# A change to a kernel

A Trainium2 kernel in raw Bass. Each change is traced through the code before it is run; then its result is given, and at the end why.

## The inputs

From the reference program:

~~~python
D_MODEL = 1024
BATCH = 1
SEQ = 512
DEPTH = 2
EPS = 1e-6
D_FF = 2816
CONV_WIDTH = 4
D_RG = D_MODEL // 2
RG_BLOCKS = 8
RG_C = 8.0
ML_HEADS = 4
D_ML = D_MODEL // 2
ML_HEAD_DIM = D_ML // ML_HEADS
ML_CHUNK = 128
D_AB_IN = 2 * D_RG + 4 * D_ML + 2 * ML_HEADS
NSA_HEADS = 16
NSA_GROUPS = 4
NSA_HEAD_DIM = 64
NSA_KV = NSA_GROUPS * NSA_HEAD_DIM
NSA_WIDTH = NSA_HEADS * NSA_HEAD_DIM
CMP_BLOCK = 32
CMP_STRIDE = 16
CMP_HIDDEN = 256
SEL_BLOCK = 64
SEL_TOPN = 8
WINDOW = 256
NSA_QBLOCK = 64
NSA_BRANCHES = 3
D_NSA_IN = NSA_WIDTH + 6 * NSA_KV + NSA_BRANCHES * NSA_HEADS
FORCED_SCORE = 1e6
N_EVEN = (DEPTH + 1) // 2
N_ODD = DEPTH // 2
GRID_W = 64
QBLOCK = 128
NORM_EPS = 1e-6
ROPE_THETA = 10000.0
NEG_INF = -1e30
MLA_HEADS = 8
MLA_Q_RANK = 384
MLA_KV_RANK = 256
MLA_NOPE = 64
MLA_ROPE = 32
MLA_V = 64
DIL_PAIRS = ((128, 1), (512, 4), (2048, 16))
DIL_HALF = 64
DIL_SLOTS = 4
DIL_GROUPS = len(DIL_PAIRS)
DIL_HEADS = DIL_SLOTS * DIL_GROUPS
DIL_HEAD_DIM = 64
def setup_inputs(seed=0):
    out = dict(first_inputs(seed))
    for name, value in second_inputs(seed + 1).items():
        if name != "x":
            out[name + "_2"] = value
    return out
def setup_inputs(seed=0):
    import zlib
    import numpy as np
    out = dict(_drawn_inputs(seed))
    spreads = {}
    factors = {'rg_b_r': 8.0,
     'rg_b_i': 8.0,
     'ml_conv_b': 6.174,
     'ml_b_i': 200.0,
     'nsa_pe_k': 8.0,
     'nsa_k_b1': 8.0,
     'nsa_v_b1': 7.851,
     'nsa_b_gate': 4.164,
     'mix_norm_ab_2': 7.399,
     'mla_q_norm_2': 8.0,
     'mla_kv_norm_2': 8.0,
     'mix_norm_c_2': 8.0,
     'gqa_q_norm_2': 8.0,
     'gqa_k_norm_2': 8.0,
     'ffn_norm_2': 2.8,
     'final_norm_2': 22.935}
    for name, (base, spread) in spreads.items():
        noise = np.random.default_rng([zlib.crc32(name.encode()), seed]).standard_normal(out[name].shape)
        drawn = base * np.exp(spread * noise) if base else spread * noise
        out[name] = __import__('jax').numpy.asarray(drawn.astype(out[name].dtype))
    for name, factor in factors.items():
        out[name] = (out[name] * factor).astype(out[name].dtype)
    return out
~~~

## The kernel

This version passes the check below. Parts that the changes do not touch are left out, as marked.

~~~python
from contextlib import ExitStack, contextmanager
import numpy as np
import concourse.bass as bass
from concourse import mybir
F32 = mybir.dt.float32
F32R = mybir.dt.float32r
ARENA = 26800
ACT = mybir.ActivationFunctionType
ALU = mybir.AluOpType
AX = mybir.AxisListType.X
ds = bass.ds
P = 128
T = 512
D = 1024
KD = D // P
D_FF = 2816
KF = D_FF // P
# ... lines 18 to 86 left out
    at, out = 0, {}
# ... lines 88 to 105 left out
def lay_out(i):
# ... lines 107 to 114 left out
    ab = i["ab_w_in"][0]
# ... lines 116 to 118 left out
    rg, ml = [], []
# ... lines 120 to 157 left out
    gq, gkv = i["gqa_w_q_2"][0], i["gqa_w_kv_2"][0]
# ... lines 159 to 186 left out
        self.count, self.loop = 0, None
    def mark(self, what=None):
        self.count += self.by
        if what is not None:
            assert (self.name, what) not in self.seen, what
            self.seen[self.name, what] = (self.count, self.loop)
        return self.by
    def per(self, loop):
        return self.known.get((self.name, "per", loop), (1, 1))
    def at(self, what, it, loop, back):
        assert not self.known or (self.name, what) in self.known, (self.name, what)
        count, within = self.known.get((self.name, what), (1, None))
        if within is None:
            return self.lead + count
        per, trips = self.per(within)
        if it is None or within != loop:
            return self.lead + count + per * (trips - 1)
        return it * per + (self.lead + count - back * per)
class Engine:
    def __init__(self, eng, own, counts, more=()):
        self.eng, self.own, self.counts = eng, own, counts
        self.raised = ([own] if own else []) + list(more)
        self.it = self.loop_tag = None
        self.chunk = 0
    def mark(self, what=None):
        return self.own.mark(what)
    def now(self):
        if self.it is None:
            return self.own.lead + self.own.count
        return self.it * self.own.per(self.loop_tag)[0] + (self.own.lead + self.own.count)
    def at(self, who, what, back=0):
        return self.counts[who].at(what, self.it, self.loop_tag, back)
# ... lines 219 to 225 left out
    def used(self):
        self.chunk += 1
        return self.own.mark(("chunk", self.chunk - 1))
    @contextmanager
    def loop(self, trips, tag):
        base = {c.name: c.count for c in self.raised}
        with self.eng.Fori(0, trips) as it:
            self.it, self.loop_tag = it, tag
            for c in self.raised:
                c.loop = tag
            yield it
        for c in self.raised:
            per = c.count - base[c.name]
            c.seen[c.name, "per", tag] = (per, trips)
            c.count = base[c.name] + per * trips
            c.loop = None
        self.it = self.loop_tag = None
def build(nc, arrays, columns_at, tables_at, out, marks, stages=None):
    seen = {}
    with ExitStack() as ctx:
# ... lines 246 to 252 left out
        with ExitStack() as room:
            xn = room.enter_context(nc.sbuf_tensor("xn", [P, KD * T], F32))[:, :].rearrange("p (k t) -> p k t", k=KD)
            arena = room.enter_context(nc.sbuf_tensor("arena", [P, ARENA], F32))
# ... lines 256 to 262 left out
        work = room.enter_context(nc.sbuf_tensor("work", [P, 4 * T], F32))[:, :].rearrange("p (k t) -> p k t", k=4)
        psum = ctx.enter_context(nc.psum_tensor("psum", [P, 8, T], F32))
        bank = lambda b: psum[:, b, :]
        def col(name, a=0, n=None):
            at, width = columns_at[name]
            return colbuf[:, at + a:at + a + (width - a if n is None else n)]
        def tab(name, a=0, n=None):
            stage = next(s for s, names in TABLES.items() if name in names)
            at, width = tables_at[stage][0][name]
            return tabbuf[stage][:, at + a:at + a + (width - a if n is None else n)]
        def dyn_col(name, it, step, a=0, n=1):
# ... lines 274 to 276 left out
        tensor_done, scalar_done, vector_done = sem("tensor_done"), sem("scalar_done"), sem("vector_done")
# ... lines 278 to 280 left out
        unit_hi, unit_ready, unit_used, silu_ready, hidden_ready, x_updated = (
# ... lines 282 to 304 left out
        def product(out, w, rhs, n, width=P, at=0, wait=None):
            for k in range(n):
                if wait is not None:
                    wait(k)
                ins = nc.tensor.matmul(out, w[:, at + k * width:at + (k + 1) * width], rhs[k],
                                       start=k == 0, stop=k == n - 1)
            return ins
        def normed(pe, tag):
            return lambda k: pe.eng.wait_ge(vector_done, pe.at("vector", (tag, "normed", k)))
        xn_tiles = [xn[:, k, :] for k in range(KD)]
# ... lines 315 to 339 left out
        def norm_scalar(act, tag, src, dst, n, ready, after=None):
            tiled = tag == "m2" and "n1" in todo
            if not tiled:
                act.eng.wait_ge(*ready)
            if after is None:
                for k in range(n):
                    if tiled:
                        act.eng.wait_ge(vector_done, act.at("vector", ("n1", "normed", k)))
                    nc.scalar.activation(dst[k], src[k], ACT.Square).then_inc(scalar_done, act.mark((tag, "square", k)))
            root(act, tag)
        def norm_tensor(pe, tag, dst, n, b=0, after=None):
            if after is not None:
                pe.eng.wait_ge(summed, KD * after)
                ins = nc.tensor.matmul(bank(b), ones, rstd[:, :], start=True, stop=True)
            else:
                for k in range(n):
                    pe.eng.wait_ge(scalar_done, pe.at("scalar", (tag, "square", k)))
                    ins = nc.tensor.matmul(bank(b), ones, dst[k], start=k == 0, stop=k == n - 1)
            ins.then_inc(tensor_done, pe.mark((tag, "sum")))
        def mean(dve, tag, b, n):
            dve.eng.wait_ge(tensor_done, dve.at("tensor", (tag, "sum")))
            dve.eng.wait_ge(vector_done, dve.now())
            nc.vector.tensor_scalar(rstd[:, :], bank(b), 1.0 / n, EPS, ALU.mult, ALU.add).then_inc(vector_done, dve.mark())
            dve.eng.wait_ge(vector_done, dve.now())
            nc.vector.reciprocal(rstd[:, :], rstd[:, :]).then_inc(vector_done, dve.mark((tag, "mean")))
        def norm_vector(dve, tag, src, dst, n, gain, b=0):
            mean(dve, tag, b, n * P)
            dve.eng.wait_ge(vector_done, dve.now())
            dve.eng.wait_ge(scalar_done, dve.at("scalar", (tag, "rstd")))
            for k in range(n):
                nc.vector.scalar_tensor_tensor(dst[k], src[k], gain(k), rstd[:, :], ALU.mult, ALU.mult).then_inc(vector_done, dve.mark((tag, "normed", k)))
        def square_tile(act, no, it, j, buf, updated):
            act.eng.wait_ge(*updated)
            nc.scalar.activation(buf, x[:, ds(it * 2 + j, 1), :].rearrange("p a t -> p (a t)"), ACT.Square).then_inc(squared, 1)
# ... lines 374 to 377 left out
        def sum_tile(dve, no, it, j, buf):
# ... lines 379 to 381 left out
            nc.vector.tensor_tensor(rstd[:, :], rstd[:, :], buf, ALU.add).then_inc(summed, 1)
# ... lines 383 to 395 left out
        def ffn_sync(sp, tag, n, after_mixer):
# ... lines 397 to 402 left out
            with sp.eng.Fori(0, KF // 2) as it:
                for j in range(2):
                    sp.eng.wait_ge(unit_ready, it * 4 + (UNITS * n + 2 * j + 2))
                    sp.eng.dma_start(ring[:, ffn_slot(sp, j), 0:2 * unit_size(True)],
                                     arrays["gate_up"][ds(it * 2 + (KF * n + j), 1)].rearrange("a p n -> (a p) n")).then_inc(slot_loaded[ffn_slot(sp, j)], 16)
# ... lines 408 to 415 left out
        def split_product(out, b, hi, lo, tiles, start, stop, wait=None):
            for m, k in enumerate(tiles):
                if wait is not None:
                    wait(k)
# ... lines 420 to 424 left out
        def ffn_tensor(pe, tag, n):
            def normed(k):
                pe.eng.wait_ge(vector_done, pe.at("vector", (tag, "x_lo", k)))
            if after_of[tag] is not None:
                norm_tensor(pe, tag, None, KD, b=7, after=after_of[tag])
            else:
                for k in range(KD):
                    pe.eng.wait_ge(scalar_done, pe.at("scalar", (tag, "square", k)))
                    nc.tensor.matmul(bank(7), ones, work[:, k % 4, :], start=k == 0, stop=k == KD - 1).then_inc(
                        tensor_done, pe.mark((tag, "sum") if k == KD - 1 else (tag, "square used", k)))
            with pe.eng.Fori(0, KF // 2) as it:
                for j in range(2):
                    pe.eng.wait_ge(hidden_ready, it * 2 + (KF * n + j + 1))
                    pe.eng.wait_ge(unit_ready, it * 4 + (UNITS * n + 2 * j + 5))
# ... lines 439 to 450 stand in the diff
        def ffn_scalar(act, tag, n, ready):
            act.eng.wait_ge(*ready)
            for k in range(KD if after_of[tag] is None else 0):
                if k >= 4:
                    act.eng.wait_ge(tensor_done, act.at("tensor", (tag, "square used", k - 4)))
                nc.scalar.activation(work[:, k % 4, :], x[:, k, :], ACT.Square).then_inc(scalar_done, act.mark((tag, "square", k)))
# ... lines 457 to 465 left out
            def up_step(h, j, last=False):
                ahead = split_hi(*place_of(h, j, 1), up=not last)
                next(ahead)
                act.eng.wait_ge(unit_used, h * 4 + (UNITS * n + 2 * j + 3))
                act.eng.wait_ge(hidden_ready, h * 2 + (KF * n + j + 1))
                nc.scalar.activation(work[:, j, :], bank(2 * j), ACT.Silu).then_inc(silu_ready, 1)
# ... lines 472 to 478 stand in the diff
            for k in range(KD):
                act.eng.wait_ge(vector_done, act.at("vector", (tag, "y", k)))
                nc.scalar.copy(x_hi[:, k, :], work[:, k % 4, :]).then_inc(scalar_done, act.mark((tag, "x_hi", k)))
            with act.eng.Fori(0, KF // 2 - 1) as it:
                for j in range(2):
                    up_step(it, j)
            up_step(KF // 2 - 1, 0)
            up_step(KF // 2 - 1, 1, last=True)
            with act.eng.Fori(0, KD // 2 - 1) as it:
                for j in range(2):
                    for _ in split_hi(*place_of(it + KF // 2, j, 1), up=False):
                        pass
                    square_down(it, j)
            for _ in split_hi(KF // 2 + KD // 2 - 1, 1, up=False):
# ... lines 493 to 496 left out
        def ffn_vector(dve, tag, n, gain, scale):
# ... lines 498 to 503 left out
            def up_step(h, j, last=False):
                split_lo(*place_of(h, j, 1), up=not last)
                dve.eng.wait_ge(silu_ready, h * 2 + (KF * n + j + 1))
                dve.eng.wait_ge(unit_used, h * 4 + (UNITS * n + 2 * j + 4))
                dve.eng.wait_ge(hidden_ready, h * 2 + (KF * n + j + 1))
                prod = work[:, 2 + j, :]
                tile = lambda t: (t[:, ds(h * 2 + j, 1), :]).rearrange("p a t -> p (a t)")
                nc.vector.tensor_tensor(prod, work[:, j, :], bank(2 * j + 1), ALU.mult).then_inc(vector_done, dve.mark())
# ... lines 512 to 514 left out
                nc.vector.tensor_tensor(tile(hid_lo), prod, tile(hid_hi).bitcast(F32), ALU.subtract).then_inc(hidden_ready, 1)
            def down_step(h, j, last=False):
# ... lines 517 to 520 left out
                nc.vector.scalar_tensor_tensor(tile, bank(4 + j), scale, tile, ALU.mult, ALU.add).then_inc(x_updated, 1)
# ... lines 522 to 525 left out
            for k in range(KD + 1):
                if k < KD:
                    if k >= 4:
                        dve.eng.wait_ge(vector_done, dve.at("vector", (tag, "x_lo", k - 4)))
                    nc.vector.scalar_tensor_tensor(work[:, k % 4, :], x[:, k, :], col("gains", gain * KD + k, 1), rstd[:, :],
                                                   ALU.mult, ALU.mult).then_inc(vector_done, dve.mark((tag, "y", k)))
                if k >= 1:
                    dve.eng.wait_ge(scalar_done, dve.at("scalar", (tag, "x_hi", k - 1)))
                    dve.eng.wait_ge(vector_done, dve.at("vector", (tag, "y", k - 1)))
                    nc.vector.tensor_tensor(x_lo[:, k - 1, :], work[:, (k - 1) % 4, :], x_hi[:, k - 1, :].bitcast(F32),
                                            ALU.subtract).then_inc(vector_done, dve.mark((tag, "x_lo", k - 1)))
            with dve.loop(KF // 2 - 1, (tag, "up")) as it:
                for j in range(2):
                    up_step(it, j)
            up_step(KF // 2 - 1, 0)
            up_step(KF // 2 - 1, 1, last=True)
# ... lines 542 to 545 left out
            down_step(KD // 2 - 1, 0)
            down_step(KD // 2 - 1, 1, last=True)
            dve.chunk += UNITS // 2
        def out_sync(sp, tag, name, n):
            with sp.loop(KD // 2, (tag, "out")) as it:
# ... lines 551 to 567 stand in the diff
            sum_start(dve)
            with dve.loop(KD // 2, (tag, "out")) as it:
# ... lines 570 to 576 stand in the diff
        def end_tensor(pe, ready):
            pe.eng.wait_ge(vector_done, pe.at("vector", ready))
            for i in range(4):
                for h in range(2):
                    for k in range(4):
                        ins = nc.tensor.transpose(bank(2 * i + h)[:, P * k:P * (k + 1)],
                                                  xn[:, 4 * h + k, P * i:P * (i + 1)], ident)
# ... lines 584 to 599 left out
        ab_mixed_tiles = [ab_mixed[:, k, :] for k in (0, 1, 2, 3, 5, 6, 7, 8)]
# ... lines 601 to 612 left out
        ml = carve(12, T)
# ... lines 614 to 628 left out
        def ab_tensor(pe):
            norm_tensor(pe, "ab", xn_tiles, KD, after=after_of["ab"])
            pe.eng.wait_ge(slot_loaded[pe.slot()], pe.chunk_loaded())
            w = ring[:, pe.slot(), :]
            product(bank(1)[0:36, :], w, xn_tiles, KD, width=36, wait=normed(pe, "ab")).then_inc(tensor_done, pe.used())
            with pe.loop(4, "rg"):
                pe.eng.wait_ge(slot_loaded[pe.slot()], pe.chunk_loaded())
                product(bank(4), ring[:, pe.slot(), :], xn_tiles, KD).then_inc(tensor_done, pe.used())
                pe.eng.wait_ge(slot_loaded[pe.slot()], pe.chunk_loaded())
                w = ring[:, pe.slot(), :]
                pe.eng.wait_ge(scalar_done, pe.at("scalar", "rg gelu", back=1))
                product(bank(5), w, xn_tiles, KD).then_inc(tensor_done, pe.mark("rg ga"))
                pe.eng.wait_ge(scalar_done, pe.at("scalar", "rg ig", back=1))
                pe.eng.wait_ge(vector_done, pe.at("vector", "rg conv"))
                nc.tensor.matmul(bank(6), w[:, 1024:1152], rgt("conv"), start=True, stop=True).then_inc(tensor_done, pe.mark("rg r"))
                nc.tensor.matmul(bank(7), w[:, 1152:1280], rgt("conv"), start=True, stop=True).then_inc(tensor_done, pe.used())
# ... lines 645 to 651 left out
            with pe.loop(4, "ml") as it:
                pe.eng.wait_ge(slot_loaded[pe.slot()], pe.chunk_loaded())
                w = ring[:, pe.slot(), :]
                product(bank(0), w, xn_tiles, KD).then_inc(tensor_done, pe.mark("ml q"))
                product(bank(1), w, xn_tiles, KD, at=1024).then_inc(tensor_done, pe.used())
                pe.eng.wait_ge(vector_done, pe.at("vector", "ml begin"))
                pe.eng.wait_ge(scalar_done, pe.at("scalar", "ml sq", back=1))
# ... lines 659 to 667 left out
                pe.eng.wait_ge(scalar_done, pe.at("scalar", "ml o", back=1))
                product(bank(3), w, xn_tiles, KD, at=1024).then_inc(tensor_done, pe.used())
                pe.eng.wait_ge(vector_done, pe.at("vector", "ml h", back=1))
                nc.tensor.matmul(bank(4), ones[0:4, :], spread[0:4, 0, ds(it, 1), :].rearrange("p a t -> p (a t)"), start=True, stop=False)
                nc.tensor.matmul(bank(4), ident, tab("future"), start=False, stop=True).then_inc(tensor_done, pe.mark("ml M"))
# ... lines 673 to 696 left out
                for c in range(NC_):
                    at = slice(c * CH, (c + 1) * CH)
                    ins = nc.tensor.matmul(bank(7)[:, at], ones, mlt("P")[:, at], start=True, stop=c == 0)
                    if c:
                        ins = nc.tensor.matmul(bank(7)[:, at], state[:, c - 1, P:2 * P], mlt("qs")[:, at], start=False, stop=True)
# ... lines 702 to 709 stand in the diff
            nc.scalar.activation(lamx(1), lamx(0), ACT.Exp, scale=-1.0).then_inc(scalar_done, act.mark("rg exp lam"))
            act.eng.wait_ge(vector_done, act.at("vector", "ml |f|"))
            nc.scalar.activation(row("t0"), row("af"), ACT.Exp, scale=-1.0).then_inc(scalar_done, act.mark())
            act.eng.wait_ge(scalar_done, act.now())
            nc.scalar.activation(row("t1"), row("t0"), ACT.Ln, bias=1.0).then_inc(scalar_done, act.mark("ml ln"))
# ... lines 715 to 718 left out
            with act.loop(4, "rg") as it:
                act.eng.wait_ge(tensor_done, act.at("tensor", "rg ga"))
                act.eng.wait_ge(vector_done, act.at("vector", "rg mixed", back=1))
# ... lines 722 to 734 left out
            with act.loop(4, "ml") as it:
# ... lines 736 to 740 left out
                act.eng.wait_ge(vector_done, act.at("vector", "ml mixed"))
# ... lines 742 to 754 left out
        def conv4(dve, out, src, taps, bias):
            nc.vector.tensor_scalar(out, src, taps(3), bias, ALU.mult, ALU.add).then_inc(vector_done, dve.mark())
# ... lines 757 to 763 left out
        def ab_vector(dve):
            norm_vector(dve, "ab", x_tiles, xn_tiles, KD, model_norm(1))
# ... lines 766 to 770 left out
            nc.vector.tensor_scalar(lamx(2), lamx(1), 2.0, None, ALU.add).then_inc(vector_done, dve.mark())
# ... lines 772 to 780 left out
            for n in (15, 13, 11, 9, 7, 5, 3):
                nc.vector.scalar_tensor_tensor(lamx(5), lamx(5), 1.0 / n, lamx(4), ALU.add, ALU.mult).then_inc(vector_done, dve.mark())
                dve.eng.wait_ge(vector_done, dve.now())
            nc.vector.scalar_tensor_tensor(lamx(5), lamx(5), 1.0, lamx(3), ALU.add, ALU.mult).then_inc(vector_done, dve.mark())
# ... lines 785 to 787 left out
            nc.vector.scalar_tensor_tensor(lamx(7), lamx(5), 2.0, lamx(6), ALU.mult, ALU.add).then_inc(vector_done, dve.mark())
# ... lines 789 to 792 left out
            nc.vector.tensor_scalar(row("li"), bank(1)[0:4, :], col("ml_bi")[0:4, :], None, ALU.add).then_inc(vector_done, dve.mark())
            nc.vector.tensor_scalar(row("f"), bank(1)[32:36, :], col("ml_bf")[32:36, :], None, ALU.add).then_inc(vector_done, dve.mark())
# ... lines 795 to 806 left out
            for c in range(NC_):
# ... lines 808 to 810 left out
                nc.vector.tensor_tensor(row("m", c * CH, CH), row("M", c * CH, CH), row("b", c * CH, CH), ALU.add).then_inc(vector_done, dve.mark())
                nc.vector.tensor_scalar(row("t0", c * CH, CH), row("M", c * CH, CH), -1.0, m0, ALU.mult, ALU.add).then_inc(vector_done, dve.mark())
# ... lines 813 to 815 left out
            for a, n in enumerate(("M", "sc", "em")):
                for h in range(4):
                    nc.vector.tensor_scalar(spread[0:4, a, h, :], row(n), tab("sel4", h, 1)[0:4, :], None, ALU.mult).then_inc(vector_done, dve.mark())
            with dve.loop(4, "rg") as it:
# ... lines 820 to 824 left out
                nc.vector.scalar_tensor_tensor(rgt("w"), rgt("v"), 1.0, rgt("t"), ALU.add, ALU.mult).then_inc(vector_done, dve.mark())
# ... lines 826 to 833 left out
                nc.vector.tensor_tensor_scan(rgt("h"), rgt("a"), rgt("w"), 0.0, ALU.mult, ALU.add).then_inc(vector_done, dve.mark())
# ... lines 835 to 891 left out
        MIXERS["ab"] = {"sync": ab_sync, "tensor": ab_tensor, "scalar": ab_scalar, "vector": ab_vector}
# ... lines 893 to 908 left out
        def att_tensor(pe, tag, steps, buf):
            p, pT, _ = buf
            turned = psum[:, 4:6, :].rearrange("p b t -> p (b t)")
            last = len(steps) - 1
# ... lines 913 to 940 left out
        def att_scalar(act, tag, steps, buf, mixed):
            p, pT, stats = buf
            last = len(steps) - 1
# ... lines 944 to 971 left out
        def att_vector(dve, tag, steps, buf):
            p, _, stats = buf
            last = len(steps) - 1
# ... lines 975 to 1024 left out
        def ns_steps(it=None):
# ... lines 1026 to 1060 left out
        def nsa_tensor(pe):
# ... lines 1062 to 1121 left out
            pe.eng.wait_ge(scalar_done, pe.at("scalar", ("nsa", "mixed", 1)))
# ... lines 1123 to 1148 left out
        def nsa_vector(dve):
# ... lines 1150 to 1152 left out
            nc.vector.tensor_tensor(ns_b1, bank(2)[:, 0:4], col("nsa_b1"), ALU.add).then_inc(vector_done, dve.mark("nsa b1"))
# ... lines 1154 to 1178 left out
        lat = carve(6, T)
        lat_n = carve(5, T)
        m2_t = carve(2, T)
        mla_q, mla_k = carve(2, T), carve(2, T)
# ... lines 1183 to 1188 left out
        MLA_SCALE = float(96) ** -0.5
# ... lines 1190 to 1216 left out
        def m2_sync(sp):
            load(sp, arrays["mla_z"][0], 3072)
            load(sp, arrays["mla_z"][1][:, 0:2816], 2816)
            with sp.loop(4, "mla") as it:
                sp.first = sp.chunk
                load(sp, arrays["mla_q"][ds(it, 1)].rearrange("a p n -> (a p) n"), 576, 2)
                load(sp, arrays["mla_kv"][ds(it, 1)].rearrange("a p n -> (a p) n"), 512, 2)
            with sp.loop(2, "dil") as it:
# ... lines 1225 to 1229 left out
            out_sync(sp, "m2", "ab2_out", 6)
        lat_q = [lat[:, k, :] for k in range(3)]
        lat_kv = [lat[:, 3 + k, :] for k in range(2)]
        lat_qn = [lat_n[:, k, :] for k in range(3)]
        lat_kvn = [lat_n[:, 3 + k, :] for k in range(2)]
        def m2_tensor(pe):
            norm_tensor(pe, "m2", xn_tiles, KD, after=after_of["m2"])
            pe.eng.wait_ge(slot_loaded[pe.slot()], pe.chunk_loaded())
            w = ring[:, pe.slot(), :]
            for j in range(3):
                ins = product(bank(j), w, xn_tiles, KD, at=1024 * j, wait=normed(pe, "m2") if j == 0 else None)
                if j < 2:
                    ins.then_inc(tensor_done, pe.mark(("m2 z", j)))
# ... lines 1243 to 1257 stand in the diff
                pe.eng.wait_ge(slot_loaded[pe.slot()], pe.chunk_loaded())
                w = ring[:, pe.slot(), :]
                product(bank(0)[0:96, :], w, lat_qn, 3, width=96).then_inc(tensor_done, pe.mark(("mla q", 0)))
# ... lines 1261 to 1276 stand in the diff
            pe.eng.wait_ge(scalar_done, pe.at("scalar", ("mla", "mixed", 0)))
            steps = dil_steps()
            with pe.loop(2, "dil"):
                pe.eng.wait_ge(scalar_done, pe.at("scalar", ("dil", "mixed", 0), back=1))
                for n in range(2):
                    pe.eng.wait_ge(slot_loaded[pe.slot()], pe.chunk_loaded())
                    w = ring[:, pe.slot(), :]
                    for j in range(3):
                        ins = product(bank(3 * n + j), w, xn_tiles, KD, at=1024 * j)
                        if j < 2:
                            ins.then_inc(tensor_done, pe.mark(("dil qk", 3 * n + j)))
                    ins.then_inc(tensor_done, pe.used())
                pe.eng.wait_ge(slot_loaded[pe.slot()], pe.chunk_loaded())
                w = ring[:, pe.slot(), :]
                for c in range(4):
                    for k in range(KD):
                        ins = nc.tensor.matmul(bank(6 + c // 2)[:, 256 * (c % 2):256 * (c % 2) + 256], by_class(xn[:, k, :])[:, c, :],
                                               w[:, 256 * k:256 * (k + 1)], start=k == 0, stop=k == KD - 1)
                ins.then_inc(tensor_done, pe.used())
# ... lines 1296 to 1298 left out
                for c in range(4):
                    for k in range(KD):
                        ins = nc.tensor.matmul(bank(0)[:, P * c:P * (c + 1)], by_class(xn[:, k, :])[:, c, :],
                                               w[:, P * k:P * (k + 1)], start=k == 0, stop=k == KD - 1)
                ins.then_inc(tensor_done, pe.used())
# ... lines 1304 to 1306 left out
            pe.eng.wait_ge(scalar_done, pe.at("scalar", ("dil", "mixed", 0)))
            out_tensor(pe, "m2", m2_mixed_tiles, 6)
        def m2_scalar(act, ready):
            def mla_mixed(group):
                return m2_mixed[:, ds(act.it, 1), :].rearrange("p a t -> p (a t)")
# ... lines 1312 to 1322 stand in the diff
                nc.scalar.copy(m2_t[0:96, 1, :], bank(1)[0:96, :]).then_inc(scalar_done, act.mark(("mla raw", 1)))
                for h in range(2):
                    act.eng.wait_ge(tensor_done, act.at("tensor", ("mla k", h)))
                    nc.scalar.copy(mla_k[0:64, h, :], bank(2 + h)[0:64, :]).then_inc(scalar_done, act.mark(("mla k", h)))
                att_scalar(act, "mla", steps, m2_buf, mla_mixed)
            steps = dil_steps()
            with act.loop(2, "dil"):
# ... lines 1330 to 1336 left out
            act.chunk += 8
            out_scalar(act, "m2")
        def m2_vector(dve):
            norm_vector(dve, "m2", x_tiles, xn_tiles, KD, model_norm(7))
            first = dve.chunk
# ... lines 1342 to 1363 stand in the diff
                dve.eng.wait_ge(tensor_done, dve.at("tensor", ("chunk", first + 3)))
                nc.vector.tensor_copy(mla_v[:, :, :], bank(4).rearrange("p (i n) -> p i n", i=4)).then_inc(vector_done, dve.mark(("mla q", 1)))
                att_vector(dve, "mla", steps, m2_buf)
            steps = dil_steps()
            for s in range(2):
                nc.vector.memset(dil_q[64 - 64 * s:128 - 64 * s, s, :, :], 0.0).then_inc(vector_done, dve.mark())
            with dve.loop(2, "dil"):
# ... lines 1371 to 1380 left out
            out_vector(dve, "m2")
        MIXERS["m2"] = {"sync": m2_sync, "tensor": m2_tensor, "scalar": m2_scalar, "vector": m2_vector}
# ... lines 1383 to 1392 left out
        def gqa_steps(it=None):
# ... lines 1394 to 1412 left out
        def gqa_tensor(pe):
            def raw(tag):
                for j in range(2):
                    pe.eng.wait_ge(slot_loaded[pe.slot()], pe.chunk_loaded())
                    product(bank(j), ring[:, pe.slot(), :], xn_tiles, KD).then_inc(tensor_done, pe.used())
            def sums(tag, before, back=0):
                for j in range(2):
                    pe.eng.wait_ge(scalar_done, pe.at("scalar", (before, "square", j), back=back))
                    nc.tensor.matmul(bank(4 + j), tab("ones64"), gq_sq[:, j, :], start=True, stop=True).then_inc(tensor_done, pe.mark((tag, "sum", j)))
            def rotate(tag):
                for j in range(2):
                    pe.eng.wait_ge(vector_done, pe.at("vector", (tag, "normed", j)))
                    nc.tensor.matmul(bank(2 + j), tab("gqa_rot"), gq_n[:, j, :], start=True, stop=True).then_inc(tensor_done, pe.mark((tag, "rot", j)))
# ... lines 1426 to 1428 left out
            product(bank(0), w, xn_tiles, KD, wait=normed(pe, "gqa x")).then_inc(tensor_done, pe.mark("gqa k"))
            product(bank(1), w, xn_tiles, KD, at=1024).then_inc(tensor_done, pe.used())
# ... lines 1431 to 1437 left out
            ins.then_inc(tensor_done, pe.used())
# ... lines 1439 to 1443 left out
            with pe.loop(3, "gqa") as it:
# ... lines 1445 to 1448 left out
                pe.eng.wait_ge(scalar_done, pe.at("scalar", ("gqa", "mixed", 1), back=1))
# ... lines 1450 to 1453 left out
            pe.eng.wait_ge(scalar_done, pe.at("scalar", ("gqa", "mixed", 1)))
            pe.eng.wait_ge(vector_done, pe.at("vector", ("gql", "rotated")))
            att_tensor(pe, "gql", gqa_steps(), gq_buf)
            pe.eng.wait_ge(scalar_done, pe.at("scalar", ("gql", "mixed", 1)))
            out_tensor(pe, "gqa", gq_mixed_tiles, 8)
        def gqa_scalar(act, ready):
            def taken(tag, by=None):
                for j in range(2):
                    act.eng.wait_ge(tensor_done, act.at("tensor", ("chunk", act.chunk + j) if by is None else by[j]))
                    if by is None:
                        act.eng.wait_ge(vector_done, act.at("vector", (tag, "normed", j)))
# ... lines 1465 to 1487 left out
        def gqa_vector(dve):
            def norms(tag, gain):
                for j in range(2):
                    dve.eng.wait_ge(tensor_done, dve.at("tensor", (tag, "sum", j)))
                    nc.vector.tensor_scalar(gq_r[:, j, :], bank(4 + j), 1.0 / 64, EPS, ALU.mult, ALU.add).then_inc(vector_done, dve.mark())
                    dve.eng.wait_ge(vector_done, dve.now())
                    nc.vector.reciprocal(gq_r[:, j, :], gq_r[:, j, :]).then_inc(vector_done, dve.mark((tag, "mean", j)))
                for j in range(2):
                    dve.eng.wait_ge(scalar_done, dve.at("scalar", (tag, "rstd", j)))
                    nc.vector.scalar_tensor_tensor(gq_n[:, j, :], gq_raw[:, j, :], gain, gq_r[:, j, :], ALU.mult, ALU.mult).then_inc(vector_done, dve.mark((tag, "normed", j)))
            def rotated(tag, scale, outs):
                for j in range(2):
                    dve.eng.wait_ge(vector_done, dve.now())
                    nc.vector.scalar_tensor_tensor(gq_r[:, j, :], gq_n[:, j, :], scale, tab("gqa_cos"), ALU.mult, ALU.mult).then_inc(vector_done, dve.mark())
                    dve.eng.wait_ge(tensor_done, dve.at("tensor", (tag, "rot", j)))
                    nc.vector.scalar_tensor_tensor(gq_t, bank(2 + j), scale, tab("gqa_sin"), ALU.mult, ALU.mult).then_inc(vector_done, dve.mark())
                    dve.eng.wait_ge(vector_done, dve.now())
                    for n, (half, to) in enumerate(outs(j)):
                        nc.vector.tensor_tensor(to, gq_r[half, j, :], gq_t[half, :], ALU.add).then_inc(
# ... lines 1507 to 1517 left out
            with dve.loop(3, "gqa") as it:
                norms("gqa", col("gqa_gq"))
# ... lines 1520 to 1522 left out
            norms("gql", col("gqa_gq"))
# ... lines 1524 to 1529 left out
        todo = stages or ["f0", "ab", "f1", "f2", "nsa", "f3", "n1", "m2", "f4", "gqa", "f5", "n2"]
        FFN = {"f0": (0, 0, 0.5), "f1": (1, 2, 0.5), "f2": (2, 3, 0.5), "f3": (3, 5, 0.5), "f4": (4, 8, 1.0), "f5": (5, 10, 1.0)}
        updating = [s for s in todo if s in FFN or s in MIXERS]
        stage_no = {s: n for n, s in enumerate(updating)}
        after_of = {s: stage_no[todo[i - 1]] + 1 if i > 0 and todo[i - 1] in stage_no else None for i, s in enumerate(todo)}
        def ready_for(e, i):
# ... lines 1536 to 1544 stand in the diff
            if s in tables_at:
                sp.eng.dma_start(tabbuf[s][:, 0:tables_at[s][1]], arrays["t_" + s]).then_inc(tables_loaded, 16)
            sp.base = sp.chunk
            MIXERS[s]["sync"](sp)
        def wait_tables(e, s):
            mixers = [m for m in todo if m in MIXERS]
# ... lines 1551 to 1556 left out
        def _(eng):
            sp = Engine(eng, None, counts, [counts["slot0"], counts["slot1"]])
            start_sync(sp)
            for i, s in enumerate(todo):
                if s in FFN:
                    ffn_sync(sp, s, FFN[s][0], i > 0 and todo[i - 1] in MIXERS)
# ... lines 1563 to 1595 left out
        def _(eng):
# ... lines 1597 to 1599 left out
            eng.sem_inc(hidden_ready, 2)
            eng.sem_inc(x_updated, 2)
            start_vector(dve)
            for i, s in enumerate(todo):
# ... lines 1604 to 1609 left out
                    norm_vector(dve, s, x_tiles, x_tiles if s == "n1" else xn_tiles, KD, model_norm(6 if s == "n1" else 11))
                elif s == "end":
# ... lines 1612 to 1614 left out
                    nc.vector.tensor_copy(xn[:, :, :], x[:, :, :]).then_inc(vector_done, dve.mark("end"))
# ... lines 1616 to 1646 left out
~~~

## The check

Each version is built for the chip and then run in the instruction-level simulator with its race detector on. The run must end, and the outputs must be finite and agree with the reference within bounds. A version can fail by a data race, a semaphore race, a deadlock, NaN or inf, wrong values, a read of memory that it has not written, or a refusal by the build. The simulator fills memory that was never written with NaN and refuses most reads of bytes that still belong to an earlier tile.

## Change 1, to the kernel above

~~~diff
--- before.py
+++ after.py
@@ -439,12 +439,13 @@
                     split_product(bank(2 * j), 0, x_hi, x_lo, range(KD), True, True, normed if j == 0 else None).then_inc(unit_used, 1)
                     pe.eng.wait_ge(unit_ready, it * 4 + (UNITS * n + 2 * j + 6))
                     split_product(bank(2 * j + 1), 1, x_hi, x_lo, range(KD), True, True).then_inc(unit_used, 1)
-            pe.eng.wait_ge(hidden_ready, KF * (n + 1) + 2)
+            pe.eng.wait_ge(hidden_ready, KF * n + KF // 2 + 2)
             with pe.eng.Fori(0, KD // 2) as it:
                 for j in range(2):
-                    pe.eng.wait_ge(x_updated, it * 2 + (KD * n + j + 1))
+                    pe.eng.wait_ge(x_updated, it * 2 + (KD * stage_no[tag] + j + 1))
                     pe.eng.wait_ge(unit_ready, it * 4 + (UNITS * n + UP + 2 * j + 5))
                     split_product(bank(4 + j), 0, hid_hi, hid_lo, range(KF // 2), True, False).then_inc(unit_used, 1)
+                    pe.eng.wait_ge(hidden_ready, KF * (n + 1) + 2)
                     pe.eng.wait_ge(unit_ready, it * 4 + (UNITS * n + UP + 2 * j + 6))
                     split_product(bank(4 + j), 1, hid_hi, hid_lo, range(KF // 2, KF), False, True).then_inc(unit_used, 1)
             pe.chunk += UNITS // 2
@@ -472,7 +473,7 @@
                 for _ in ahead:
                     pass
             def square_down(h, j):
-                square_tile(act, stage_no[tag], h, j, work[:, j, :], (x_updated, h * 2 + (KD * n + j + 3)))
+                square_tile(act, stage_no[tag], h, j, work[:, j, :], (x_updated, h * 2 + (KD * stage_no[tag] + j + 3)))
             for _ in split_hi(0, 0, True):
                 pass
             root(act, tag)
@@ -551,17 +552,18 @@
                 sp.first = sp.chunk
                 for j in range(2):
                     load(sp, arrays[name][ds(it * 2 + j, 1)].rearrange("a p n -> (a p) n"), n * P, 2)
-        def out_tensor(pe, tag, mixed, n):
-            with pe.loop(KD // 2, (tag, "out")):
+        def out_tensor(pe, tag, mixed, n, last=None):
+            wait = lambda k: pe.eng.wait_ge(*last) if last is not None and k == n - 1 else None
+            with pe.loop(KD // 2, (tag, "out")) as it:
                 for j in range(2):
                     pe.eng.wait_ge(slot_loaded[pe.slot()], pe.chunk_loaded())
                     w = ring[:, pe.slot(), :]
-                    pe.eng.wait_ge(vector_done, pe.at("vector", (tag, "x", j), back=1))
-                    product(bank(j), w, mixed, n).then_inc(tensor_done, pe.used())
+                    pe.eng.wait_ge(x_updated, it * 2 + (KD * stage_no[tag] + j + 1))
+                    product(bank(j), w, mixed, n, wait=wait if j == 0 else None).then_inc(tensor_done, pe.used())
         def out_scalar(act, tag):
             with act.loop(KD // 2, (tag, "out")) as it:
                 for j in range(2):
-                    square_tile(act, stage_no[tag], it, j, xn[:, j, :], (vector_done, act.at("vector", (tag, "x", j))))
+                    square_tile(act, stage_no[tag], it, j, xn[:, j, :], (x_updated, it * 2 + (KD * stage_no[tag] + j + 3)))
             act.chunk += 2
         def out_vector(dve, tag):
             first = dve.chunk
@@ -570,7 +572,7 @@
                 for j in range(2):
                     dve.eng.wait_ge(tensor_done, dve.at("tensor", ("chunk", first + j)))
                     tile = x[:, ds(it * 2 + j, 1), :].rearrange("p a t -> p (a t)")
-                    nc.vector.tensor_tensor(tile, bank(j), tile, ALU.add).then_inc(vector_done, dve.mark((tag, "x", j)))
+                    nc.vector.tensor_tensor(tile, bank(j), tile, ALU.add).then_inc(x_updated, 1)
                     sum_tile(dve, stage_no[tag], it, j, xn[:, j, :])
             dve.chunk += 2
         y_rows = arena[:, 0:4 * D].rearrange("p (i n) -> p i n", i=4)
@@ -702,8 +704,7 @@
                 ins.then_inc(tensor_done, pe.mark("ml den"))
             pe.eng.wait_ge(scalar_done, pe.at("scalar", "ml sq"))
             squares_sum("ml last ss")
-            pe.eng.wait_ge(vector_done, pe.at("vector", "ml last mixed"))
-            out_tensor(pe, "ab", ab_mixed_tiles, 8)
+            out_tensor(pe, "ab", ab_mixed_tiles, 8, last=(vector_done, pe.at("vector", "ml last mixed")))
         def ab_scalar(act, ready):
             norm_scalar(act, "ab", x_tiles, xn_tiles, KD, ready, after=after_of["ab"])
             act.eng.wait_ge(vector_done, act.at("vector", "rg |lam|"))
@@ -1243,15 +1244,14 @@
             ins.then_inc(tensor_done, pe.used())
             pe.eng.wait_ge(slot_loaded[pe.slot()], pe.chunk_loaded())
             w = ring[:, pe.slot(), :]
-            for j in range(2):
-                product(bank(3 + j), w, xn_tiles, KD, at=1024 * j).then_inc(tensor_done, pe.mark(("m2 z", 3 + j)))
+            product(bank(3), w, xn_tiles, KD).then_inc(tensor_done, pe.mark(("m2 z", 3)))
+            norm_tensor(pe, "mla gq", lat_qn, 3, b=6)
+            product(bank(4), w, xn_tiles, KD, at=1024).then_inc(tensor_done, pe.mark(("m2 z", 4)))
             product(bank(5)[0:96, :], w, xn_tiles, KD, width=96, at=2048).then_inc(tensor_done, pe.used())
-            norm_tensor(pe, "mla gq", lat_qn, 3, b=6)
             norm_tensor(pe, "mla gkv", lat_kvn, 2, b=7)
             pe.eng.wait_ge(vector_done, pe.at("vector", "m2 z"))
-            nc.tensor.matmul(bank(0)[0:96, :], tab("mla_rot")[0:96, :], lat[0:96, 5, :], start=True, stop=True).then_inc(tensor_done, pe.mark("mla rot k"))
-            pe.eng.wait_ge(vector_done, pe.at("vector", "mla k rope"))
-            pe.eng.wait_ge(vector_done, pe.at("vector", ("mla gkv", "normed", 1)))
+            nc.tensor.matmul(bank(2)[0:96, :], tab("mla_rot")[0:96, :], lat[0:96, 5, :], start=True, stop=True).then_inc(tensor_done, pe.mark("mla rot k"))
+            pe.eng.wait_ge(vector_done, pe.at("vector", ("mla gq", "normed", 2)))
             steps = mla_steps()
             with pe.loop(4, "mla"):
                 pe.eng.wait_ge(scalar_done, pe.at("scalar", ("mla", "mixed", 0), back=1))
@@ -1261,16 +1261,18 @@
                 product(bank(1)[0:96, :], w, lat_qn, 3, width=96, at=288).then_inc(tensor_done, pe.used())
                 pe.eng.wait_ge(slot_loaded[pe.slot()], pe.chunk_loaded())
                 w = ring[:, pe.slot(), :]
+                pe.eng.wait_ge(vector_done, pe.at("vector", ("mla gkv", "normed", 1)))
+                pe.eng.wait_ge(vector_done, pe.at("vector", "mla k rope"))
                 for h in range(2):
                     product(bank(2 + h)[0:64, :], w, lat_kvn, 2, width=64, at=128 * h).then_inc(tensor_done, pe.mark(("mla k", h)))
+                for h in range(2):
+                    pe.eng.wait_ge(scalar_done, pe.at("scalar", ("mla raw", h)))
+                    nc.tensor.matmul(bank(5 + h)[0:96, :], tab("mla_rot")[0:96, :], m2_t[0:96, h, :], start=True, stop=True).then_inc(tensor_done, pe.mark(("mla rot", h)))
                 for i in range(4):
                     for k in range(2):
                         ins = nc.tensor.matmul(bank(4)[:, P * i:P * (i + 1)], lat_kvn[k][:, P * i:P * (i + 1)],
                                                w[:, 256 + P * k:256 + P * (k + 1)], start=k == 0, stop=k == 1)
                 ins.then_inc(tensor_done, pe.used())
-                for h in range(2):
-                    pe.eng.wait_ge(scalar_done, pe.at("scalar", ("mla raw", h)))
-                    nc.tensor.matmul(bank(5 + h)[0:96, :], tab("mla_rot")[0:96, :], m2_t[0:96, h, :], start=True, stop=True).then_inc(tensor_done, pe.mark(("mla rot", h)))
                 pe.eng.wait_ge(scalar_done, pe.at("scalar", ("mla k", 1)))
                 pe.eng.wait_ge(vector_done, pe.at("vector", ("mla q", 1)))
                 att_tensor(pe, "mla", steps, m2_buf)
@@ -1312,11 +1314,11 @@
             def dil_mixed(group):
                 return m2_mixed[:, ds(act.it + 4, 1), :].rearrange("p a (q c) -> p (a c) q", c=4)
             norm_scalar(act, "m2", x_tiles, xn_tiles, KD, ready, after=after_of["m2"])
-            latents = (vector_done, act.at("vector", "m2 z"))
-            norm_scalar(act, "mla gq", lat_q, lat_qn, 3, latents)
-            norm_scalar(act, "mla gkv", lat_kv, lat_kvn, 2, latents)
+            norm_scalar(act, "mla gq", lat_q, lat_qn, 3, (vector_done, act.at("vector", "m2 q latents")))
+            norm_scalar(act, "mla gkv", lat_kv, lat_kvn, 2, (vector_done, act.at("vector", "m2 z")))
             steps = mla_steps()
             with act.loop(4, "mla"):
+                act.eng.wait_ge(vector_done, act.at("vector", "mla k rope"))
                 act.eng.wait_ge(tensor_done, act.at("tensor", ("mla q", 0)))
                 nc.scalar.copy(m2_t[0:96, 0, :], bank(0)[0:96, :]).then_inc(scalar_done, act.mark(("mla raw", 0)))
                 act.eng.wait_ge(tensor_done, act.at("tensor", ("chunk", act.chunk + 2)))
@@ -1342,22 +1344,25 @@
             for j in range(6):
                 dve.eng.wait_ge(tensor_done, dve.at("tensor", ("chunk", first) if j == 2 else ("chunk", first + 1) if j == 5 else ("m2 z", j)))
                 n = 96 if j == 5 else P
-                nc.vector.tensor_copy(lat[0:n, j, :], bank(j)[0:n, :]).then_inc(vector_done, dve.mark("m2 z" if j == 5 else None))
-            norm_vector(dve, "mla gq", lat_q, lat_qn, 3, lambda k: col("mla_gq", k, 1), b=6)
+                nc.vector.tensor_copy(lat[0:n, j, :], bank(j)[0:n, :]).then_inc(vector_done, dve.mark({2: "m2 q latents", 5: "m2 z"}.get(j)))
+                if j == 3:
+                    norm_vector(dve, "mla gq", lat_q, lat_qn, 3, lambda k: col("mla_gq", k, 1), b=6)
             norm_vector(dve, "mla gkv", lat_kv, lat_kvn, 2, lambda k: col("mla_gkv", k, 1), b=7)
             dve.eng.wait_ge(tensor_done, dve.at("tensor", "mla rot k"))
             at = slice(64, 96)
             nc.vector.tensor_tensor(m2_t[at, 0, :], lat[at, 5, :], tab("mla_cos")[at, :], ALU.mult).then_inc(vector_done, dve.mark())
-            nc.vector.tensor_tensor(m2_t[at, 1, :], tab("mla_sin")[at, :], bank(0)[at, :], ALU.mult).then_inc(vector_done, dve.mark())
+            nc.vector.tensor_tensor(m2_t[at, 1, :], tab("mla_sin")[at, :], bank(2)[at, :], ALU.mult).then_inc(vector_done, dve.mark())
             dve.eng.wait_ge(vector_done, dve.now())
             for h in range(2):
                 nc.vector.tensor_tensor(mla_k[at, h, :], m2_t[at, 0, :], m2_t[at, 1, :], ALU.add).then_inc(vector_done, dve.mark("mla k rope" if h else None))
             steps = mla_steps()
             with dve.loop(4, "mla"):
                 for h in range(2):
+                    dve.eng.wait_ge(scalar_done, dve.at("scalar", ("mla raw", h)))
+                    nc.vector.scalar_tensor_tensor(mla_q[0:96, h, :], m2_t[0:96, h, :], MLA_SCALE, tab("mla_cos")[0:96, :], ALU.mult, ALU.mult).then_inc(vector_done, dve.mark())
+                dve.eng.wait_ge(vector_done, dve.now())
+                for h in range(2):
                     dve.eng.wait_ge(tensor_done, dve.at("tensor", ("mla rot", h)))
-                    nc.vector.scalar_tensor_tensor(mla_q[0:96, h, :], m2_t[0:96, h, :], MLA_SCALE, tab("mla_cos")[0:96, :], ALU.mult, ALU.mult).then_inc(vector_done, dve.mark())
-                    dve.eng.wait_ge(vector_done, dve.now())
                     nc.vector.scalar_tensor_tensor(m2_t[0:96, h, :], bank(5 + h)[0:96, :], MLA_SCALE, tab("mla_sin")[0:96, :], ALU.mult, ALU.mult).then_inc(vector_done, dve.mark())
                     dve.eng.wait_ge(vector_done, dve.now())
                     nc.vector.tensor_tensor(mla_q[0:96, h, :], mla_q[0:96, h, :], m2_t[0:96, h, :], ALU.add).then_inc(vector_done, dve.mark())
@@ -1536,9 +1541,9 @@
             if i == 0:
                 return vector_done, e.at("vector", "x")
             s = todo[i - 1]
-            if s in FFN:
-                return x_updated, KD * (FFN[s][0] + 1) + 2
-            return vector_done, e.at("vector", (s, "normed", KD - 1) if s == "n1" else (s, "x", 1))
+            if s in stage_no:
+                return x_updated, KD * (stage_no[s] + 1) + 2
+            return vector_done, e.at("vector", (s, "normed", KD - 1))
         def mixer_sync(sp, s, i):
             if i:
                 sp.eng.wait_ge(*ready_for(sp, i))
~~~

### Trace

1. Hunks in order.
 a. `ffn_tensor` down half: first `hidden_ready` wait lowered to `KF * n + KF // 2 + 2`, full wait moved before the second half product; `x_updated` base becomes `KD * stage_no[tag]`. Banks 4, 5.
 b. `square_down`: same base.
 c. `out_tensor`, `out_scalar`, `out_vector`: vector mark `(tag, "x", j)` replaced by `x_updated`; optional `last` wait at the last k of j == 0. Banks 0, 1; xn[0:2].
 d. `ab_tensor`: "ml last mixed" wait passed as `last`.
 e. `m2_tensor` prologue: gq sum moved between z3 and z4; rot k goes to bank 2; loop gate is gq normed.
 f. mla loop on PE: new waits before `mla k`; rot products precede V. Banks 2, 3, 4, 5, 6.
 g. `m2_scalar`: gq squares gated by "m2 q latents"; loop waits "mla k rope" before writing m2_t.
 h. `m2_vector`: gq norm after j == 3; rope reads bank 2; cos products wait "mla raw".
 i. `ready_for`: one `x_updated` formula for every updating stage.

2. Hunk a, hidden half. KF = 22. `hidden_ready` starts at 2 and `up_step` adds one per tile with the hid_lo write. For n = 0 the new value is 13: tiles 0..10 are written, and `range(KF // 2)` reads 0..10. The second half reads 11..21 behind 24, all 22 tiles. For n = 1: 35 and 46, consistent. Is there a cycle? The vector's last up step needs `unit_used` of 10*4 + 2 + 4 = 46 at n = 0, j = 1. The up loop itself gives 44, so the constant has to include a starting count of 2, as `hidden_ready` and `x_updated` do; the tensor's own `unit_ready` waits start at +5. The up products all precede the changed wait, so the remaining hidden tiles never need a down product. Down writes banks 4 and 5 while banks 0..3 are still being read for the last up tiles: different banks. No cycle.

3. Hunks a, b, c, the `x_updated` count. `updating` gives f0 0, ab 1, f1 2, f2 3, nsa 4, f3 5, m2 6, f4 7, gqa 8, f5 9. Each does KD = 8 increments, all on the vector engine, from 2. At the start of stage s the value is 8s + 2. PE, it = 0, j = 0: needs 8s + 1; j = 1: 8s + 2; both met at once. it = 1, j = 0: 8s + 3, which is tile 0 updated, the earlier reader of that bank. it = 3, j = 1: 8s + 8, tile 5. The square waits need 8s + 3 for tile 0 and 8s + 10 for tile 7: exactly the tile read. With n kept instead of `stage_no`, f1 would have waited on 9 when 18 had been reached; the diff changes all the printed waits. `ready_for` gives 8(s + 1) + 2, the end value.

4. Does anything lose its order because the residual add no longer raises `vector_done`? The next norm on the vector engine reads x. The Trainium skill says the DRAIN does not make a same-engine read-after-write safe, so a semaphore path is needed. Path: add raises `x_updated`; `square_tile` waits on it and raises `squared`; `sum_tile` raises `summed`; PE in `norm_tensor` waits `summed` at `KD * after`; `mean` waits the PE sum. The first vector read of x after that follows all eight adds, given that `sum_tile` waits for `squared` in its omitted lines, which the data flow of buf requires. FFN stages already took this route.

5. Marks: inside the out loop the vector's own per-trip count is now 0 as far as the printed marks go. `per` becomes (0, 4), and `c.count = base + 0`; `at` and `now` use only products and sums of it, so no value breaks. No printed line still asks for `(tag, "x", j)`. `last` is computed outside the loop with `it` None, so it is a constant.

6. The old first-trip wait with back=1 also held PE until the vector's work before the out loop had finished. What replaces it? In m2, nsa and gqa the callers keep their scalar "mixed" wait just before the out products (printed for m2 and gqa; nsa has a matching wait whose successor is omitted), and that evacuation is the end of the attention chain. In ab, the replacement is `last` plus "ml sq".

7. Hunk d, mixed tiles. The order is 0, 1, 2, 3, 5, 6, 7, 8. Only k = 7, tile 8, waits for "ml last mixed". Who orders tiles 0..7? The scalar loop waits "ml mixed" on each trip, and PE waits the last trip's "ml sq". Skipping index 4 fits a lag of one head: trip it writes tile 4 + it, trip 3 writes tile 7, and tile 8 comes after the loop. "ml sq" following line 741 is in omitted lines; the back=1 use of "ml sq" at the loop head fits it being at the end of the trip. Tiles 0..3 are older vector writes.

8. Hunk d, banks. Product 0 now writes bank 0 while the vector may still be working on the last head. Is bank 0 or 1 still read? At the head of every ml trip PE writes bank 0 ("ml q") and bank 1 after only a slot wait, right after the earlier trip's "ml den". So those banks are already free of readers from the previous head at that point. The one remaining question is the bank of `squares_sum("ml last ss")`, whose definition is omitted: if it were bank 0, the out product could overwrite it before it is read. In-loop sums are taken between the q/k products and banks 2, 3, so the printed lines do not settle it. Product j = 1 into bank 1 is issued after the `last` wait, so only bank 0 is exposed.

9. Hunk e, dependence order. PE: z0, z1, z2, z3, gq sum, z4, z5, gkv sum. Vector: copies 0..3, gq norm, copies 4, 5, gkv norm. Scalar: squares of gq after copy 2, root after gq mean, then squares of gkv after "m2 z". PE's gq sum needs only copy 2 and squares; the vector's mean needs that sum; z4 and z5 need no vector event. No cycle. rstd is shared: `mean` waits `dve.now()` before rewriting it, so the gq normed reads are finished. Bank 6 holds the gq sum, bank 7 the gkv sum.

10. Bank 2 for rot k: its z2 copy is behind "m2 z", waited on. The vector reads `bank(2)[at, :]`, partitions 64..95, after "mla rot k". The loop's q products take banks 0 and 1, copied before gq normed 2, which gates them. `mla k` overwrites bank 2 only after "mla k rope", and reads lat_kvn only after gkv normed 1. Bank 5 (z5) is past "m2 z", bank 6 is past gq mean.

11. Hunks f, g, h, m2_t and mla_q. Scalar writes m2_t[0:96, 0] after "mla k rope", so the rope reads of rows 64..95 are over. PE rot h waits raw h; raw 1 needs the second q product, which is issued earlier. V then goes to bank 4, after earlier trips through the mixed wait. Vector's cos product writes mla_q after raw h; does PE still read the previous trip's mla_q? raw 0 follows "mla q" 0 of this trip, after PE waited "mixed" back=1, and raw 1 is later still, so attention reads are over. The sin product overwrites m2_t[h] after "mla rot" h (PE's read done) and after `dve.now()` (vector's own read done). The add waits `dve.now()`. Operands: two SBUF inputs both at partition 0, PSUM input alone elsewhere; legal.

12. "mla k rope" and gkv waits inside loops are marks outside any loop, so `at` returns a constant. First trip back=1 on scalar mixed asks at most for scalar work before the loop, all fed by earlier PE work. No deadlock.

13. Weighing. No fault follows from the printed lines. The riskiest new access is the ab out product's early write of bank 0; the loop head's unguarded "ml q" write to the same bank, and the retained `last` wait for tile 8, support it, while the bank of the last squares sum is unseen. A pass is forecast, with a data race on bank 0 as the remaining possibility.

Verdict before the run: it passes the check (chance of passing: 80 in 100).

### Result

The version passed the check.

## Why change 1 passed

A near version failed with a data race:

~~~text
RaceCondition: Single-core race (core 0)
WRITE(arena) without proper synchronization with prior op READ(arena) which is DVE instruction #1580, but this WRITE is only synchronized with DVE instructions through #1574.
Prior Instruction I-9381 : DVE TensorTensor out=[dt.float32@arena_set+1726464:[[26800, 32], [1, 512]]] in=[dt.float32@arena_set+1723904:[[26800, 32], [1, 512]], dt.float32@arena_set+1724416:[[26800, 32], [1, 512]]] op=AluOpType.add  update:S[vector_done]++1
Current Instruction I-6282 : ACT TensorCopy wait:S[tensor_done]>=R[Activation_tmp_6279] out=[dt.float32@arena_set+8704:[[26800, 96], [1, 512]]] in=[dt.float32@psum_set:[[4096, 96], [1, 512]]]  update:S[scalar_done]++1
~~~

From that version to this one (the hunks that bear on the fault; 5 others are left out):

~~~diff
--- before.py
+++ after.py
@@ -1319,4 +1319,5 @@
             steps = mla_steps()
             with act.loop(4, "mla"):
+                act.eng.wait_ge(vector_done, act.at("vector", "mla k rope"))
                 act.eng.wait_ge(tensor_done, act.at("tensor", ("mla q", 0)))
                 nc.scalar.copy(m2_t[0:96, 0, :], bank(0)[0:96, :]).then_inc(scalar_done, act.mark(("mla raw", 0)))
~~~

The easiest place to break is `m2_t`. Before the loop the vector engine uses it as rope scratch; the loop's first scalar copy overwrites it. Q products now start behind `("mla gq", "normed", 2)`, so PE no longer waits for "mla k rope" before feeding that copy. `m2_scalar` restores the order with `act.eng.wait_ge(vector_done, act.at("vector", "mla k rope"))`.

The near version lacks that line, and its message fits the gap. With 26800 elements per partition, 64 × 26800 = 1715200. The DVE inputs 1723904 and 1724416 lie at partition 64, offsets 8704 and 9216: `m2_t[at, 0, :]` and `m2_t[at, 1, :]`. The output is at offset 11264, `mla_k[at, 1, :]`, so #1580 is the second rope add, which carries the mark. I-6282 writes offset 8704 over 96 partitions from PSUM: `m2_t[0:96, 0, :]`.

Counting back from #1580, two adds, two products and two gkv normed instructions reach #1574, the gkv reciprocal. Likely the scalar engine had waited for that mean in `root`, whose body is left out.

The rule comes from the message: a write needs an ordering with the earlier read, and ACT was ordered only through #1574. The `x_updated` hunks of change 1 do not touch this pair.

On a chip. No chip run of this version is shown, and a pass in the simulator leaves that open.

The trace in hindsight. The forecast was right. Step 11 decided it: it says the scalar engine writes `m2_t` after "mla k rope", the line the near version lacked.

Step 6 is false on the printed marks: "held PE until the vector's work before the out loop had finished". With two marks per trip, the old j = 0 wait on trip 0 asked for base + 1 − 2 = base − 1, one short; only j = 1 asked for base.

Step 13 is false that the `last` wait helps "support" the bank 0 write. `k == n - 1` places it before k = 7, after k = 0 to 6 have written bank 0.

Step 8's doubt about the last squares sum is settled for the simulator only. Steps 4, 7 and 8 rested partly on left-out lines.

To carry over. When a change lets PE products start before an earlier vector phase ends, check each scratch tile that the products' evacuation overwrites, and find the wait on the evacuating engine that covers the phase's last read.
